# A change to a kernel

A Trainium2 kernel in Tile. Each change is traced through the code before it is run; then its result is given, and at the end why.

## The inputs

From the reference program:

~~~python
D_MODEL = 1024
BATCH = 1
SEQ = 256
DEPTH = 2
CHUNK = 64
Q_BLOCK = 128
ATTN_HEADS = 4
ATTN_WIDTH = D_MODEL // 2
ATTN_HEAD_DIM = ATTN_WIDTH // (2 * ATTN_HEADS)
POOL_WINDOWS = (2, 4, 8, 16)
POOL_GROUPS = len(POOL_WINDOWS)
POOL_WIDTH = D_MODEL // 4
POOL_GROUP_DIM = POOL_WIDTH // POOL_GROUPS
LRU_WIDTH = D_MODEL // 4
LRU_BLOCKS = 4
LRU_BLOCK_DIM = LRU_WIDTH // LRU_BLOCKS
LRU_C = 8.0
CONV_WIDTH = 4
MIX_WIDTH = ATTN_WIDTH + POOL_WIDTH + LRU_WIDTH
IN_WIDTH = 3 * ATTN_WIDTH + POOL_WIDTH + 2 * LRU_WIDTH
IN_SPLITS = (ATTN_WIDTH, 2 * ATTN_WIDTH, 3 * ATTN_WIDTH,
             3 * ATTN_WIDTH + POOL_WIDTH, 3 * ATTN_WIDTH + POOL_WIDTH + LRU_WIDTH)
D_FF = ((8 * D_MODEL // 3 + 127) // 128) * 128
N_EXPERTS = 8
TOP_K = 2
MOE_BLOCK = 256
LN_EPS = 1e-5
HEAD_NORM_EPS = 1e-5
kernel_name = 'hybrid_diffattn_pool_rglru_moe_deepnorm'
~~~

The reference program's inputs, by name, type and shape:

~~~text
x: float32 [1, 256, 1024]
w_in: float32 [2, 1024, 2304]
w_out: float32 [2, 1024, 1024]
attn_lambda: float32 [2, 4, 64]
attn_subln_g: float32 [2, 128]
pool_w: float32 [2, 4, 64, 64]
pool_scale: float32 [2, 256]
conv_w: float32 [2, 4, 256]
conv_b: float32 [2, 256]
lru_wa: float32 [2, 4, 64, 64]
lru_ba: float32 [2, 256]
lru_wi: float32 [2, 4, 64, 64]
lru_bi: float32 [2, 256]
lru_lambda: float32 [2, 256]
ln1_g: float32 [2, 1024]
ln1_b: float32 [2, 1024]
ln2_g: float32 [2, 1024]
ln2_b: float32 [2, 1024]
ffn_w_gate: float32 [1, 1024, 2816]
ffn_w_up: float32 [1, 1024, 2816]
ffn_w_down: float32 [1, 2816, 1024]
router_w: float32 [1, 1024, 8]
moe_w_gate: float32 [1, 8, 1024, 2816]
moe_w_up: float32 [1, 8, 1024, 2816]
moe_w_down: float32 [1, 8, 2816, 1024]
~~~

## The kernel

This version passes the check below.

~~~python
import math
from contextlib import ExitStack, nullcontext
import concourse.bass as bass
from concourse import mybir
from concourse._compat import with_exitstack
from concourse.masks import make_identity
F32 = mybir.dt.float32
F32R = mybir.dt.float32r
I32 = mybir.dt.int32
AF = mybir.ActivationFunctionType
ALU = mybir.AluOpType
AX = mybir.AxisListType
PSUM = bass.MemoryType.PSUM
P = 128
T = 256
NT = T // P
D = 1024
KD = D // P
DEPTH = 2
HEADS = 4
HD = 64
ATT = 512
LRU_C = 8.0
DFF = 2816
NE = 8
LN_EPS = 1e-5
HEAD_EPS = 1e-5
ALPHA = (2.0 * DEPTH) ** 0.25
NEG = -1.0e30
FC = 512
RAW_BUFS = 7
MORE_BUFS = 4
SPLIT_BUFS = 6
def bcast_rows(ap, offset, n):
    return bass.AP(tensor=ap.tensor, offset=ap.offset + offset, ap=[[0, P], [1, n]])
@with_exitstack
def trunk(ctx, tc, x, w_in, w_out, col_params, row_params, block_params,
          ln1_g, ln1_b, ln2_g, ln2_b, ffn_w_gate, ffn_w_up, ffn_w_down,
          router_w, moe_w_gate, moe_w_up, moe_w_down, out):
    nc = tc.nc
    vec, act, gp, pe = nc.vector, nc.scalar, nc.gpsimd, nc.tensor
    const = ctx.enter_context(tc.tile_pool(name="const", bufs=1))
    rawp = ctx.enter_context(tc.tile_pool(name="rawp", bufs=RAW_BUFS))
    hip = ctx.enter_context(tc.tile_pool(name="hip", bufs=SPLIT_BUFS))
    lop = ctx.enter_context(tc.tile_pool(name="lop", bufs=SPLIT_BUFS))
    dense = ctx.enter_context(ExitStack())
    mid = dense.enter_context(tc.tile_pool(name="mid", bufs=1))
    accp = dense.enter_context(tc.tile_pool(name="accp", bufs=4, space=PSUM))
    mmp = dense.enter_context(tc.tile_pool(name="mmp", bufs=3, space=PSUM))
    tpp = dense.enter_context(tc.tile_pool(name="tpp", bufs=1, space=PSUM))
    rings = [rawp] * RAW_BUFS
    taken = [0]
    def raw_tile(shape):
        pool = rings[taken[0] % len(rings)]
        taken[0] += 1
        raw = pool.tile(shape, F32, tag="raw", name="raw")
        return raw
    def weight(src, halves=False):
        _, na, nb = src.shape
        raw = raw_tile([P, na, nb])
        for s in (slice(0, na // 2), slice(na // 2, na)) if halves else (slice(0, na),):
            nc.sync.dma_start(raw[:, s, :], src[:, s, :])
        parts = []
        for a0 in range(0, na, na // 2):
            s = slice(a0, a0 + na // 2)
            hi = hip.tile([P, na // 2, nb], F32R, tag="hi", name="hi")
            act.copy(hi, raw[:, s, :])
            lo = lop.tile([P, na // 2, nb], F32R, tag="lo", name="lo")
            vec.tensor_sub(lo, raw[:, s, :], hi.bitcast(F32))
            parts += [(hi[:, i, :], lo[:, i, :]) for i in range(na // 2)]
        return parts
    def part(w, s):
        return w[0][:, s], w[1][:, s]
    def cols(w, c0, n):
        return w[:, c0:c0 + n].rearrange("(k p) n -> p k n", p=P)
    def rows(w, k0, n):
        return w[k0 * P:(k0 + n) * P, :].rearrange("(k p) n -> p k n", p=P)
    def split_to(hi, lo, src):
        act.copy(hi, src)
        vec.tensor_sub(lo, src, hi.bitcast(F32))
    def after(instruction):
        return tc.issue_after(instruction.ins) if instruction is not None else nullcontext()
    def mm3(ps, lhs, rhs, first, last):
        (lh, ll), (rh, rl) = lhs, rhs
        pe.matmul(ps, lh, rh, start=first, stop=False)
        pe.matmul(ps, ll, rh, start=False, stop=False)
        return pe.matmul(ps, lh, rl, start=False, stop=last)
    x_nat = const.tile([P, NT, D], F32, tag="x_nat", name="x_nat")
    ident = const.tile([P, P], F32, tag="ident", name="ident")
    make_identity(nc, ident)
    NPAR = 36
    base = {nm: 16 + 4 * i for i, nm in enumerate(("conv_b", "ba", "bi", "lam", "psc"))}
    par = mid.tile([P, NPAR], F32, tag="par", name="par")
    negl = mid.tile([P, DEPTH], F32, tag="negl", name="negl")
    clam = mid.tile([P, 4], F32, tag="clam", name="clam")
    gsub = mid.tile([P, DEPTH, P], F32, tag="gsub", name="gsub")
    rt_raw = const.tile([P, KD, NE], F32, tag="rt_raw", name="rt_raw")
    cnt = mid.tile([P, 2, T], F32, tag="cnt", name="cnt")
    bd = mid.tile([P, 3, DEPTH, 2, P], F32, tag="bd", name="bd")
    def pcol(nm, l, h):
        c = base[nm] + 2 * l + h
        return par[:, c:c + 1]
    def conv_col(l, j, h):
        c = (l * 4 + j) * 2 + h
        return par[:, c:c + 1]
    expo = const.tile([P, 8], F32, tag="expo", name="expo")
    gp.memset(expo, -0.5)
    def rsqrt(dst, src, scale, eps, n):
        gp.tensor_scalar(dst, src, float(scale), float(eps), op0=ALU.mult, op1=ALU.add)
        gp.tensor_tensor(dst, dst, expo[:, :n], op=ALU.pow)
    def layer_norm(ln, xs, dst, g_t, b_t, t):
        st = ln.tile([P, 2, 6], F32, tag="st", name="st", bufs=2)
        for n in range(2):
            vec.bn_stats(st[:, n, :], xs[:, n * 512:(n + 1) * 512])
        mv = ln.tile([P, 2], F32, tag="mv", name="mv", bufs=2)
        vec.bn_aggr(mv, st.rearrange("p a b -> p (a b)"))
        rs = ln.tile([P, 1], F32, tag="rs", name="rs", bufs=2)
        rsqrt(rs, mv[:, 1:2], 1.0, LN_EPS, 1)
        for n in range(2):
            s = slice(n * 512, (n + 1) * 512)
            vec.scalar_tensor_tensor(dst[:, s], xs[:, s], mv[:, 0:1], g_t[:, s], op0=ALU.subtract, op1=ALU.mult)
            vec.scalar_tensor_tensor(dst[:, s], dst[:, s], rs, b_t[:, s], op0=ALU.mult, op1=ALU.add)
    def transposed_split(tpp, src, hi, lo, t):
        for h in range(2):
            tp = tpp.tile([P, 4, P], F32, tag="tp", name="tp")
            for k in range(4):
                pe.transpose(tp[:, k, :], src[:, (4 * h + k) * P:(4 * h + k + 1) * P], ident)
            s = (slice(None), slice(4 * h, 4 * h + 4), slice(t * P, (t + 1) * P))
            split_to(hi[s], lo[s], tp)
    def gb(g, b, l):
        g_b = raw_tile([P, 2, D])
        nc.sync.dma_start(g_b[:, 0, :], bcast_rows(g, l * D, D))
        nc.sync.dma_start(g_b[:, 1, :], bcast_rows(b, l * D, D))
        return g_b[:, 0, :], g_b[:, 1, :]
    def new_xT():
        return (mid.tile([P, KD, T], F32R, tag="xh", name="xh"), mid.tile([P, KD, T], F32R, tag="xl", name="xl"))
    def project(src, c0):
        w = weight(cols(src, c0, 256))
        ps = mmp.tile([P, 2, T], F32, tag="mm", name="mm")
        for c in range(2):
            s = slice(c * P, (c + 1) * P)
            for k in range(KD):
                mm3(ps[:, c, :], part(w[k], s), (xT[0][:, k, :], xT[1][:, k, :]), k == 0, k == KD - 1)
        return ps
    def project_rows(ps, w, t):
        tok = slice(t * P, (t + 1) * P)
        for k in range(KD):
            mm3(ps, (xT[0][:, k, tok], xT[1][:, k, tok]), w[k], k == 0, k == KD - 1)
    def tmp(i, shape, name):
        tile = mid.tile(shape, F32, tag="t%d" % i, name=name)
        return tile
    few = mid.tile([P, 16], F32, tag="few", name="few")
    gp.iota(few, pattern=[[1, 16]], base=1, channel_multiplier=0, allow_small_or_imprecise_dtypes=True)
    vec.reciprocal(few, few)
    for g, w in enumerate((2, 4, 8, 16)):
        s = slice((g % 2) * 64, (g % 2) * 64 + 64)
        gp.memset(cnt[s, g // 2, :], 1.0 / w)
        gp.tensor_copy(cnt[s, g // 2, 0:w], few[s, 0:w])
    par_rows = mid.tile([NPAR, P], F32, tag="t2", name="par_rows")
    lv = mid.tile([P, DEPTH, 2, 2, HD], F32, tag="pT", name="lv")
    gp.memset(bd, 0.0)
    gp.dma_start(par_rows, col_params)
    def load_params():
        for j in range(2):
            s = slice(j * 64, (j + 1) * 64)
            nc.sync.dma_start(bd[s, :, :, :, s].rearrange("c n l h d -> c (n l h) d"),
                              block_params.rearrange("n l (h j) c d -> j c (n l h) d", j=2)[j])
        n = DEPTH * 4 * HD
        nc.sync.dma_start(lv.rearrange("p l a b d -> p (l a b d)"), bcast_rows(row_params, 0, n))
        nc.sync.dma_start(gsub.rearrange("p l d -> p (l d)"), bcast_rows(row_params, n, DEPTH * P))
        nc.sync.dma_start(rt_raw, router_w.rearrange("o (k p) e -> p (o k) e", p=P))
    def params():
        tp = tpp.tile([P, 4, P], F32, tag="tp", name="tp")
        pe.transpose(tp[:, 0, 0:NPAR], par_rows, ident[0:NPAR, 0:NPAR])
        vec.tensor_copy(par, tp[:, 0, 0:NPAR])
        lamc = par[:, base["lam"]:base["lam"] + 4]
        sp = {k: mid.tile([P, 4], F32, tag="sp" + k, name="sp" + k) for k in "atsqp"}
        act.activation(sp["a"], lamc, AF.Abs)
        act.activation(sp["t"], sp["a"], AF.Exp, scale=-1.0)
        vec.tensor_scalar_add(sp["s"], sp["t"], 2.0)
        vec.reciprocal(sp["s"], sp["s"])
        vec.tensor_mul(sp["s"], sp["s"], sp["t"])
        vec.tensor_mul(sp["q"], sp["s"], sp["s"])
        vec.tensor_scalar_mul(sp["p"], sp["q"], 1.0 / 17)
        for n in (15, 13, 11, 9, 7, 5, 3):
            vec.scalar_tensor_tensor(sp["p"], sp["p"], 1.0 / n, sp["q"], op0=ALU.add, op1=ALU.mult)
        vec.scalar_tensor_tensor(sp["p"], sp["p"], 1.0, sp["s"], op0=ALU.add, op1=ALU.mult)
        vec.tensor_scalar(sp["t"], lamc, -1.0, 0.0, op0=ALU.mult, op1=ALU.max)
        vec.scalar_tensor_tensor(sp["p"], sp["p"], 2.0, sp["t"], op0=ALU.mult, op1=ALU.add)
        vec.tensor_scalar_mul(clam, sp["p"], -LRU_C)
    def row_forms():
        lvp = mid.tile([P, DEPTH, 2, HD], F32, tag="lvp", name="lvp")
        vec.tensor_mul(lvp, lv[:, :, :, 0, :], lv[:, :, :, 1, :])
        lvs = mid.tile([P, DEPTH, 2], F32, tag="lvs", name="lvs")
        vec.reduce_sum(lvs, lvp, axis=AX.X)
        lve = mid.tile([P, DEPTH, 2], F32, tag="lve", name="lve")
        act.activation(lve, lvs, AF.Exp)
        for l in range(DEPTH):
            lam_init = 0.8 - 0.6 * math.exp(-0.3 * l)
            vec.scalar_tensor_tensor(negl[:, l:l + 1], lve[:, l, 1:2], -lam_init, lve[:, l, 0:1],
                                     op0=ALU.add, op1=ALU.subtract)
            vec.tensor_scalar_mul(gsub[:, l, :], gsub[:, l, :], 1.0 - lam_init)
    def acc_banks():
        return [[accp.tile([P, 512], F32, tag="acc", name="acc") for n in range(2)] for t in range(NT)]
    def rows_times(pa, t, lhs, w, first, last):
        tok = slice(t * P, (t + 1) * P)
        for n in range(2):
            s = slice(n * 512, (n + 1) * 512)
            for k in range(2):
                mm = mm3(pa[t][n], (lhs[0][:, k, tok], lhs[1][:, k, tok]), part(w[k], s), first and k == 0, last and k == 1)
        return mm
    def residual_norm(pa, g_t, b_t, xs, t):
        for n in range(2):
            s = slice(n * 512, (n + 1) * 512)
            vec.scalar_tensor_tensor(xs[:, t, s], x_nat[:, t, s], ALPHA, pa[t][n], op0=ALU.mult, op1=ALU.add)
        layer_norm(const, xs[:, t, :], x_nat[:, t, :], g_t, b_t, t)
    def mixer(l, mixT, then):
        v = mid.tile([P, NT, ATT], F32, tag="v", name="v")
        if l == 0:
            nc.sync.dma_start(x_nat[:, 0, :], x[0:P, :])
        w = [weight(cols(w_in[l], 2 * ATT, 256), l == 0)]
        if l == 0:
            nc.sync.dma_start(x_nat[:, 1, :], x[P:2 * P, :])
            for t in range(NT):
                transposed_split(tpp, x_nat[:, t, :], xT[0], xT[1], t)
        w += [weight(cols(w_in[l], 2 * ATT + 256, 256))]
        for t in range(NT):
            ps = mmp.tile([P, 2, 256], F32, tag="mm", name="mm")
            for c in range(2):
                project_rows(ps[:, c, :], w[c], t)
            act.copy(v[:, t, :], ps.rearrange("p a b -> p (a b)"))
            if l == 0 and t == 0:
                params()
        ps = project(w_in[l], 1792)
        xr = tmp(0, [P, 2, 3 + T], "xr")
        gp.memset(xr[:, :, 0:3], 0.0)
        act.copy(xr[:, :, 3:], ps)
        qT = mid.tile([P, HEADS, T], F32, tag="qT", name="qT")
        kT = mid.tile([P, HEADS, T], F32, tag="kT", name="kT")
        def qk(dst, c0, c):
            act.copy(dst[:, 2 * c:2 * c + 2, :], project(w_in[l], c0 + 256 * c))
        qk(qT, 0, 0)
        if l == 0:
            load_params()
        qk(kT, ATT, 0)
        if l == 0:
            row_forms()
        xc = tmp(1, [P, 2, T], "xc")
        for h in range(2):
            vec.tensor_scalar(xc[:, h, :], xr[:, h, 0:T], conv_col(l, 0, h), pcol("conv_b", l, h),
                              op0=ALU.mult, op1=ALU.add)
            for j in range(1, 4):
                vec.scalar_tensor_tensor(xc[:, h, :], xr[:, h, j:j + T], conv_col(l, j, h), xc[:, h, :],
                                         op0=ALU.mult, op1=ALU.add)
        gates = {}
        for n, nm, b in ((1, "wa", "ba"), (2, "wi", "bi")):
            pg = mmp.tile([P, 2, T], F32, tag="mm", name="mm")
            for h in range(2):
                pe.matmul(pg[:, h, :], bd[:, n, l, h, :], xc[:, h, :], start=True, stop=True)
            gt = tmp(n + 1, [P, 2, T], "gate_" + nm)
            for h in range(2):
                act.activation(gt[:, h, :], pg[:, h, :], AF.Sigmoid, bias=pcol(b, l, h))
            gates[nm] = gt
        av = tmp(4, [P, 2, T], "av")
        th = tmp(0, [P, 2, T], "th")
        for h in range(2):
            c_ = clam[:, 2 * l + h:2 * l + h + 1]
            act.activation(av[:, h, :], gates["wa"][:, h, :], AF.Exp, scale=c_)
            act.activation(th[:, h, :], gates["wa"][:, h, :], AF.Tanh, scale=c_)
        a2 = tmp(5, [P, 2, T], "a2")
        vec.tensor_mul(a2, av, av)
        vec.scalar_tensor_tensor(a2, a2, 1.0, th, op0=ALU.add, op1=ALU.mult)
        act.activation(a2, a2, AF.Sqrt, scale=-1.0)
        vec.tensor_mul(gates["wi"], gates["wi"], xc)
        vec.tensor_mul(a2, a2, gates["wi"])
        hs = tmp(2, [P, 2, T], "hs")
        for h in range(2):
            vec.tensor_tensor_scan(hs[:, h, :], av[:, h, :], a2[:, h, :], 0.0, op0=ALU.mult, op1=ALU.add)
        ps = project(w_in[l], 2048)
        xg = tmp(0, [P, 2, T], "xg")
        act.copy(xg, ps)
        gl = tmp(1, [P, 2, T], "gl")
        vec.tensor_mul(gl, xg, xg)
        vec.tensor_scalar(gl, gl, 0.044715, 1.0, op0=ALU.mult, op1=ALU.add)
        vec.tensor_mul(gl, gl, xg)
        act.activation(gl, gl, AF.Tanh, scale=math.sqrt(2.0 / math.pi))
        vec.scalar_tensor_tensor(gl, gl, 1.0, xg, op0=ALU.add, op1=ALU.mult)
        vec.scalar_tensor_tensor(gl, gl, 0.5, hs, op0=ALU.mult, op1=ALU.mult)
        split_to(mixT[0][:, 6:8, :], mixT[1][:, 6:8, :], gl)
        qk(qT, 0, 1)
        qk(kT, ATT, 1)
        probs = []
        for b in range(NT):
            ke = (b + 1) * P
            hpb = 512 // ke
            tok = slice(b * P, (b + 1) * P)
            sc = []
            for h0 in range(0, HEADS, hpb):
                for m in range(2):
                    pt = mmp.tile([P, hpb, ke], F32, tag="mm", name="sc")
                    r = slice(m * HD, (m + 1) * HD)
                    for j in range(hpb):
                        pe.matmul(pt[:, j, :], qT[r, h0 + j, tok], kT[r, h0 + j, 0:ke], start=True, stop=True)
                    sc.append((h0, m, pt))
            nm = mid.tile([P, 2, HEADS], F32, tag="nm", name="nm")
            rs = mid.tile([P, 2, HEADS], F32, tag="rs%d" % b, name="rs_")
            pr = mid.tile([P, 2, HEADS, ke], F32, tag="pr%d" % b, name="pr")
            for h0, m, pt in sc:
                hs_ = slice(h0, h0 + hpb)
                vec.memset(pt[0:64, :, ke - 64:ke], NEG)
                vec.tensor_reduce(nm[:, m, hs_], pt, axis=AX.X, op=ALU.max)
                vec.tensor_scalar_mul(nm[:, m, hs_], nm[:, m, hs_], -(HD ** -0.5))
                for j in range(hpb):
                    act.activation(pr[:, m, h0 + j, :], pt[:, j, :], AF.Exp, bias=nm[:, m, h0 + j:h0 + j + 1],
                                   scale=HD ** -0.5, accum_out=rs[:, m, h0 + j:h0 + j + 1])
            ratio = mid.tile([P, HEADS], F32, tag="ratio", name="ratio")
            vec.reciprocal(ratio, rs[:, 1, :])
            vec.scalar_tensor_tensor(ratio, ratio, negl[:, l:l + 1], rs[:, 0, :], op0=ALU.mult, op1=ALU.mult)
            vec.reciprocal(rs[:, 0, :], rs[:, 0, :])
            for h in range(HEADS):
                vec.scalar_tensor_tensor(pr[:, 0, h, :], pr[:, 1, h, :], ratio[:, h:h + 1], pr[:, 0, h, :],
                                         op0=ALU.mult, op1=ALU.add)
            probs.append((pr, rs))
        ps = project(w_in[l], 1536)
        PAD = 16
        L = PAD + T
        up = tmp(6, [P, 2, L], "up")
        gp.memset(up[:, :, 0:PAD], 0.0)
        act.copy(up[:, :, PAD:], ps)
        s2 = tmp(0, [P, 2, L], "s2")
        s4 = tmp(1, [P, 2, L], "s4")
        s8 = tmp(3, [P, L], "s8")
        s16 = tmp(4, [P, L], "s16")
        vec.tensor_add(s2[:, :, 1:L], up[:, :, 1:L], up[:, :, 0:L - 1])
        vec.tensor_add(s4[:, :, 3:L], s2[:, :, 3:L], s2[:, :, 1:L - 2])
        vec.tensor_add(s8[:, 7:L], s4[:, 1, 7:L], s4[:, 1, 3:L - 4])
        vec.tensor_add(s16[:, 15:L], s8[:, 15:L], s8[:, 7:L - 8])
        pm = tmp(5, [P, 2, T], "pm")
        vec.tensor_mul(pm[0:64, 0, :], s2[0:64, 0, PAD:], cnt[0:64, 0, :])
        vec.tensor_mul(pm[64:, 0, :], s4[64:, 0, PAD:], cnt[64:, 0, :])
        vec.tensor_mul(pm[0:64, 1, :], s8[0:64, PAD:], cnt[0:64, 1, :])
        vec.tensor_mul(pm[64:, 1, :], s16[64:, PAD:], cnt[64:, 1, :])
        vec.tensor_sub(pm, pm, up[:, :, PAD:])
        def values(b):
            pr, rs = probs[b]
            pT = mid.tile([P, NT, HEADS, P], F32, tag="pT", name="pT")
            for kt in range(b + 1):
                tp = tpp.tile([P, HEADS, P], F32, tag="tp", name="tp")
                for h in range(HEADS):
                    pe.transpose(tp[:, h, :], pr[:, 0, h, kt * P:(kt + 1) * P], ident)
                act.copy(pT[:, kt, :, :], tp)
            po = mmp.tile([P, HEADS, P], F32, tag="mm", name="mm")
            for h in range(HEADS):
                for kt in range(b + 1):
                    pe.matmul(po[:, h, :], pT[:, kt, h, :], v[:, kt, h * P:(h + 1) * P], start=(kt == 0), stop=(kt == b))
            yo = tmp(b, [P, HEADS, P], "yo")
            sq = tmp(2, [P, P], "sq")
            ms = mid.tile([P, HEADS], F32, tag="ms%d" % b, name="ms")
            for h in range(HEADS):
                act.activation(sq, po[:, h, :], AF.Square, scale=rs[:, 0, h:h + 1], accum_out=ms[:, h:h + 1])
            rr = mid.tile([P, HEADS], F32, tag="rr%d" % b, name="rr")
            rsqrt(rr, ms, 1.0 / (2 * HD), HEAD_EPS, HEADS)
            vec.tensor_mul(rr, rr, rs[:, 0, :])
            for h in range(HEADS):
                vec.scalar_tensor_tensor(yo[:, h, :], po[:, h, :], rr[:, h:h + 1], gsub[:, l, :],
                                         op0=ALU.mult, op1=ALU.mult)
            return yo
        def turn_heads(b, yo):
            tok = slice(b * P, (b + 1) * P)
            tp = tpp.tile([P, HEADS, P], F32, tag="tp", name="tp")
            for h in range(HEADS):
                pe.transpose(tp[:, h, :], yo[:, h, :], ident)
            split_to(mixT[0][:, 0:4, tok], mixT[1][:, 0:4, tok], tp)
        def pool_linear():
            pg = mmp.tile([P, 2, T], F32, tag="mm", name="mm")
            for h in range(2):
                pe.matmul(pg[:, h, :], bd[:, 0, l, h, :], pm[:, h, :], start=True, stop=True)
            for h in range(2):
                act.activation(mixT[0][:, 4 + h, :], pg[:, h, :], AF.Copy, scale=pcol("psc", l, h))
                vec.scalar_tensor_tensor(mixT[1][:, 4 + h, :], pg[:, h, :], pcol("psc", l, h),
                                         mixT[0][:, 4 + h, :].bitcast(F32), op0=ALU.mult, op1=ALU.subtract)
        pa = acc_banks()
        lhs = lambda k0: [m[:, k0:k0 + 2, :] for m in mixT]
        yo0 = values(0)
        w = weight(rows(w_out[l], 6, 2))
        for t in range(NT):
            rows_times(pa, t, lhs(6), w, True, False)
        yo1 = values(1)
        turn_heads(0, yo0)
        pool_linear()
        g_t, b_t = gb(ln1_g, ln1_b, l)
        xs = mid.tile([P, NT, D], F32, tag="pr1", name="xs")
        blocks = (0, 2, 4)
        ws = [weight(rows(w_out[l], k0, 2)) for k0 in blocks]
        mm = None
        for t in range(NT):
            for k0, w in zip(blocks, ws):
                with after(mm if t > 0 and k0 == blocks[0] else None):
                    mm = rows_times(pa, t, lhs(k0), w, False, k0 == blocks[-1])
                if t == 0 and k0 == 2:
                    turn_heads(1, yo1)
            residual_norm(pa, g_t, b_t, xs, t)
            then(t)
    def dense_ffn(then):
        NCH = DFF // 256
        hTs = {}
        def hT_tile(j):
            ht = mid.tile([P, 2, 2, T], F32R, tag=("qT", "kT", "v", "pT")[j % 4], name="hT")
            hTs[j] = (ht[:, 0, :, :], ht[:, 1, :, :])
            return hTs[j]
        def up_part(j):
            pg = project(ffn_w_gate[0], 256 * j)
            sg = tmp(j % 2, [P, 2, T], "sg")
            act.activation(sg, pg, AF.Silu)
            pu = project(ffn_w_up[0], 256 * j)
            vec.tensor_mul(sg, pu, sg)
            split_to(*hT_tile(j), sg)
        def rows_part():
            piece = lambda i: (ffn_w_gate, ffn_w_up)[i % 2][0]
            ws = [weight(cols(piece(i), 256 * (i // 2), 256)) for i in range(3)]
            ps = {}
            for t in range(NT):
                for j in range(2):
                    ps[t, j] = mmp.tile([P, 2, 256], F32, tag="mm", name="mm")
                for i in range(3):
                    project_rows(ps[t, i // 2][:, i % 2, :], ws[i], t)
                rows_h(t, 0, ps[t, 0])
            w = weight(cols(piece(3), 256, 256))
            for t in range(NT):
                project_rows(ps[t, 1][:, 1, :], w, t)
                rows_h(t, 1, ps[t, 1])
        def rows_h(t, j, ps):
            hT = hT_tile(j) if t == 0 else hTs[j]
            sg = tmp(2 + 2 * j + t, [P, 2, P], "sg")
            act.activation(sg, ps[:, 0, :].rearrange("p (a b) -> p a b", a=2), AF.Silu)
            vec.tensor_mul(sg, ps[:, 1, :].rearrange("p (a b) -> p a b", a=2), sg)
            tp = tpp.tile([P, 2, P], F32, tag="tp", name="tp")
            for k in range(2):
                pe.transpose(tp[:, k, :], sg[:, k, :], ident)
            tok = slice(t * P, (t + 1) * P)
            split_to(hT[0][:, :, tok], hT[1][:, :, tok], tp)
        rows_part()
        pa = acc_banks()
        for j in range(2, NCH):
            up_part(j)
            if j < NCH - 1:
                w = weight(rows(ffn_w_down[0], 2 * (j - 2), 2))
                for t in range(NT):
                    rows_times(pa, t, hTs[j - 2], w, j == 2, False)
        g_t, b_t = gb(ln2_g, ln2_b, 0)
        xs = mid.tile([P, NT, D], F32, tag="pr1", name="xs")
        js = range(NCH - 3, NCH)
        ws = [weight(rows(ffn_w_down[0], 2 * j, 2)) for j in js]
        mm = None
        for t in range(NT):
            for j, w in zip(js, ws):
                with after(mm if t > 0 and j == js[0] else None):
                    mm = rows_times(pa, t, hTs[j], w, False, j == NCH - 1)
            residual_norm(pa, g_t, b_t, xs, t)
            then(t)
    def mix_tile():
        return (mid.tile([P, KD, T], F32R, tag="mixh", name="mixh"), mid.tile([P, KD, T], F32R, tag="mixl", name="mixl"))
    xT = new_xT()
    mixT = mix_tile()
    xT_next = []
    def turn_next(t):
        if t == 0:
            xT_next.extend(new_xT())
        transposed_split(tpp, x_nat[:, t, :], *xT_next, t)
    mixer(0, mixT, turn_next)
    xT, xT_next = tuple(xT_next), []
    dense_ffn(turn_next)
    xT = tuple(xT_next)
    mixT = mix_tile()
    R = lambda nm, shape, dt=F32: mid.tile(shape, dt, tag="r_" + nm, name="r_" + nm)
    ltri = R("ltri", [P, NE, NE])
    gp.memset(ltri, 1.0)
    gp.affine_select(ltri, ltri, pattern=[[1, NE], [-1, NE]], compare_op=ALU.is_gt, fill=0.0, base=0, channel_multiplier=0)
    before = R("before", [P, P])
    gp.memset(before, 1.0)
    gp.affine_select(before, before, pattern=[[1, P]], compare_op=ALU.is_gt, fill=0.0, base=0, channel_multiplier=-1)
    ones = R("ones", [P, P])
    gp.memset(ones, 1.0)
    lg = R("lg", [P, NT, NE])
    sel = R("sel", [P, NT, NE])
    place = const.tile([P, NT, NE], F32, tag="place", name="place")
    pp = []
    def route(t):
        xr_ = mid.tile([P, KD, P], F32, tag=("xh", "xl")[t], name="xr_")
        for h in range(2):
            tp = tpp.tile([P, 4, P], F32, tag="tp", name="tp")
            for k in range(4):
                pe.transpose(tp[:, k, :], x_nat[:, t, (4 * h + k) * P:(4 * h + k + 1) * P], ident)
            act.copy(xr_[:, 4 * h:4 * h + 4, :], tp)
        pl = mmp.tile([P, NE], F32, tag="mm", name="mm")
        for k in range(KD):
            pe.matmul(pl, xr_[:, k, :], rt_raw[:, k, :], start=(k == 0), stop=(k == KD - 1))
        vec.tensor_copy(lg[:, t, :], pl)
        le = lg[:, t, :, None].to_broadcast([P, NE, NE])
        lj = lg[:, t, None, :].to_broadcast([P, NE, NE])
        c1 = R("c1", [P, NE, NE])
        c2 = R("c2", [P, NE, NE])
        rank = R("rank", [P, NE])
        vec.tensor_tensor(c1, lj, le, op=ALU.is_gt)
        vec.tensor_tensor(c2, lj, le, op=ALU.is_equal)
        vec.tensor_mul(c2, c2, ltri)
        vec.tensor_add(c1, c1, c2)
        vec.reduce_sum(rank, c1, axis=AX.X)
        vec.tensor_scalar(sel[:, t, :], rank, 2.0, None, op0=ALU.is_lt)
        p_ = mmp.tile([P, NE], F32, tag="mm", name="mm")
        if t > 0:
            pe.matmul(p_, ones, sel[:, 0, :], start=True, stop=False)
        pe.matmul(p_, before, sel[:, t, :], start=(t == 0), stop=True)
        vec.scalar_tensor_tensor(place[:, t, :], p_, 1.0, sel[:, t, :], op0=ALU.add, op1=ALU.mult)
    mixer(1, mixT, route)
    pc = mmp.tile([P, NE], F32, tag="mm", name="mm")
    for t in range(NT):
        pe.matmul(pc, ones, sel[:, t, :], start=(t == 0), stop=(t == NT - 1))
    count = const.tile([P, NE + 1], I32, tag="count", name="count")
    vec.tensor_copy(count[:, 0:NE], pc)
    cmax = R("cmax", [P, 1])
    vec.tensor_reduce(cmax, pc, axis=AX.X, op=ALU.max)
    vec.tensor_copy(count[:, NE:NE + 1], cmax)
    gate = const.tile([P, NT, NE], F32, tag="gate", name="gate")
    nmx = R("nmx", [P, NT])
    vec.tensor_reduce(nmx, lg, axis=AX.X, op=ALU.max, negate=True)
    for t in range(NT):
        act.activation(gate[:, t, :], lg[:, t, :], AF.Exp, bias=nmx[:, t:t + 1])
    vec.tensor_mul(gate, gate, sel)
    den = R("den", [P, NT])
    vec.reduce_sum(den, gate, axis=AX.X)
    vec.reciprocal(den, den)
    vec.tensor_mul(gate, gate, den[:, :, None].to_broadcast([P, NT, NE]))
    dense.close()
    moe = ctx.enter_context(ExitStack())
    psA = moe.enter_context(tc.tile_pool(name="psA", bufs=4, space=PSUM))
    psB = moe.enter_context(tc.tile_pool(name="psB", bufs=2, space=PSUM))
    psC = moe.enter_context(tc.tile_pool(name="psC", bufs=1, space=PSUM))
    psD = moe.enter_context(tc.tile_pool(name="psD", bufs=1, space=PSUM))
    more = moe.enter_context(tc.tile_pool(name="more", bufs=MORE_BUFS))
    rings += [more] * MORE_BUFS
    taken[0] = 0
    mo = moe.enter_context(tc.tile_pool(name="mo", bufs=1))
    slots = mo.tile([P, P], F32, tag="slots", name="slots")
    gp.iota(slots, pattern=[[1, P]], base=1, channel_multiplier=0, allow_small_or_imprecise_dtypes=True)
    xn = (mo.tile([P, NT, D], F32R, tag="xnh", name="xnh"), mo.tile([P, NT, D], F32R, tag="xnl", name="xnl"))
    for t in range(NT):
        split_to(xn[0][:, t, :], xn[1][:, t, :], x_nat[:, t, :])
    acc = x_nat
    act.activation(acc, x_nat, AF.Copy, scale=ALPHA)
    def places(place_cols):
        O = mo.tile([P, NT, 2, P], F32R, tag="O", name="O", bufs=2)
        OT = mo.tile([P, 2, NT, P], F32R, tag="OT", name="OT", bufs=2)
        tp = psC.tile([P, 2, NT, P], F32, tag="tp", name="tp")
        for j in range(2):
            for t in range(NT):
                vec.tensor_scalar(O[:, t, j, :], slots, place_cols[:, t, j:j + 1], None, op0=ALU.is_equal)
                pe.transpose(tp[:, j, t, :], O[:, t, j, :].bitcast(F32), ident)
        act.copy(OT, tp)
        return O, OT
    def gather(O):
        xg = (mo.tile([P, KD, 2, P], F32R, tag="xgh", name="xgh"), mo.tile([P, KD, 2, P], F32R, tag="xgl", name="xgl"))
        for k in range(0, KD, 2):
            for i in range(2):
                ps = psD.tile([P, 2, 2, P], F32, tag="sg", name="ps_g")
                for j in range(2):
                    for t in range(NT):
                        pe.matmul(ps[:, j, :, :], xn[i][:, t, (k + j) * P:(k + j + 1) * P], O[:, t, :, :],
                                  start=(t == 0), stop=(t == NT - 1))
                act.copy(xg[i][:, k:k + 2, :, :], ps)
        return xg
    chunks = [(f, min(FC, DFF - f)) for f in range(0, DFF, FC)]
    def expert_weights(e):
        return [w[0][bass.ds(e, 1), :, :].rearrange("e a b -> (e a) b") for w in (moe_w_gate, moe_w_up, moe_w_down)]
    def up_part(ws, xg, j, f, n, between=None):
        pg = psA.tile([P, FC], F32, tag="gu", name="pg")
        pu = psA.tile([P, FC], F32, tag="gu", name="pu")
        kn = 2048 // n
        for k0 in range(0, KD, kn):
            if k0 + kn == KD and between is not None:
                between()
            for ps, w_ in ((pg, ws[0]), (pu, ws[1])):
                w = weight(cols(w_[k0 * P:(k0 + kn) * P, :], f, n))
                for h in range(0, kn, kn // 2):
                    ks = range(h, h + kn // 2)
                    for k in ks:
                        for i in range(2):
                            pe.matmul(ps[:, :n], xg[i][:, k0 + k, j, :], w[k][0], start=(k0 + k + i == 0), stop=False)
                    for k in ks:
                        pe.matmul(ps[:, :n], xg[0][:, k0 + k, j, :], w[k][1], start=False, stop=(k0 + k == KD - 1))
        return pg, pu
    def glu(pg, pu, n):
        sg = mo.tile([P, FC], F32, tag="sg", name="sg", bufs=2)
        act.activation(sg[:, :n], pg[:, :n], AF.Silu)
        vec.tensor_mul(sg[:, :n], pu[:, :n], sg[:, :n])
        return sg
    def turn(f, n, hh):
        nk = n // P
        tp = psC.tile([P, 4, P], F32, tag="tp", name="tp_h")
        for k in range(nk):
            pe.transpose(tp[:, k, :], hh[:, k * P:(k + 1) * P], ident)
        hT = (mo.tile([P, 4, P], F32R, tag="hTh", name="hTh", bufs=2),
              mo.tile([P, 4, P], F32R, tag="hTl", name="hTl", bufs=2))
        split_to(hT[0][:, :nk, :], hT[1][:, :nk, :], tp[:, :nk, :])
        return hT
    def down_part(ws, py, f, n, hT):
        nk = n // P
        for k0 in range(0, nk, 2):
            w = weight(rows(ws[2], f // P + k0, 2))
            for k in range(2):
                first, last = f + k0 + k == 0, f + (k0 + k + 1) * P == DFF
                halves = [(py[nn], slice(nn * 512, (nn + 1) * 512)) for nn in range(2)]
                for i in range(2):
                    for ps, s in halves:
                        pe.matmul(ps, hT[i][:, k0 + k, :], w[k][0][:, s], start=(first and i == 0), stop=False)
                for ps, s in halves:
                    pe.matmul(ps, hT[0][:, k0 + k, :], w[k][1][:, s], start=False, stop=last)
    def y_banks():
        return [psB.tile([P, 512], F32, tag="y", name="py") for n in range(2)]
    def combine(onehot, gate_cols, py):
        yh = mo.tile([P, D], F32R, tag="yh", name="yh")
        yl = mo.tile([P, D], F32R, tag="yl", name="yl")
        for n in range(2):
            s = slice(n * 512, (n + 1) * 512)
            split_to(yh[:, s], yl[:, s], py[n])
        for t in range(NT):
            for n in range(2):
                s = slice(n * 512, (n + 1) * 512)
                ps = psD.tile([P, 512], F32, tag="sg", name="ps_c")
                pe.matmul(ps, onehot[:, t, :], yh[:, s], start=True, stop=False)
                pe.matmul(ps, onehot[:, t, :], yl[:, s], start=False, stop=True)
                vec.scalar_tensor_tensor(acc[:, t, s], ps, gate_cols[:, t, :], acc[:, t, s], op0=ALU.mult, op1=ALU.add)
    pairs = {}
    def pair(e):
        if e % 2 == 0 and e < NE:
            O, OT = places(place[:, :, e:e + 2])
            pairs[e // 2] = gather(O), OT
    pair(0)
    steps = [(e, f, n) for e in range(NE) for f, n in chunks]
    prev = None
    turned = []
    for step in steps + [None]:
        now = prev
        between = lambda: turned.append(turn(*now[1:]))
        if step is not None:
            e, f, n = step
            pgu = up_part(expert_weights(e), pairs[e // 2][0], e % 2, f, n, between if now else None)
            if f + n == DFF:
                pair(e + 1)
        else:
            between()
        if now is not None:
            e1, f1, n1, _ = now
            if f1 == 0:
                py = y_banks()
            down_part(expert_weights(e1), py, f1, n1, turned.pop())
            if f1 + n1 == DFF:
                combine(pairs[e1 // 2][1][:, e1 % 2, :, :], gate[:, :, e1:e1 + 1], py)
        if step is not None:
            prev = (e, f, n, glu(*pgu, n))
    most = nc.values_load(count[0:1, NE:NE + 1], min_val=0, max_val=T)
    with tc.If(most > P):
        vec.tensor_scalar_add(slots, slots, float(P))
        with tc.For_i(0, NE, 1) as e:
            pg_e = mo.tile([P, 2, NT, 2], F32, tag="pg_e", name="pg_e")
            for j in range(2):
                vec.tensor_copy(pg_e[:, 0, :, j:j + 1], place[:, :, bass.ds(e, 1)])
                vec.tensor_copy(pg_e[:, 1, :, j:j + 1], gate[:, :, bass.ds(e, 1)])
            O, OT = places(pg_e[:, 0, :, :])
            xg = gather(O)
            ws = expert_weights(e)
            py = y_banks()
            for f, n in chunks:
                down_part(ws, py, f, n, turn(f, n, glu(*up_part(ws, xg, 0, f, n), n)))
            combine(OT[:, 0, :, :], pg_e[:, 1, :, 0:1], py)
    g_t, b_t = gb(ln2_g, ln2_b, 1)
    for t in range(NT):
        layer_norm(const, acc[:, t, :], acc[:, t, :], g_t, b_t, t)
        nc.sync.dma_start(out[t * P:(t + 1) * P, :], acc[:, t, :])
_INS = ['x', 'w_in', 'w_out', 'col_params', 'row_params', 'block_params', 'ln1_g', 'ln1_b', 'ln2_g', 'ln2_b',
        'ffn_w_gate', 'ffn_w_up', 'ffn_w_down', 'router_w', 'moe_w_gate', 'moe_w_up', 'moe_w_down']
def kernel(**inputs):
    import numpy as _np
    import concourse.bacc as _bacc
    import concourse.tile as _tile
    from concourse.bass_utils import run_bass_kernel_spmd as _run
    nc = _bacc.Bacc("TRN2", target_bir_lowering=False, num_devices=1)
    inputs = {k: _np.asarray(v) for k, v in inputs.items()}
    inputs['col_params'] = _np.concatenate([inputs[k].reshape(-1, P) for k in (
        'conv_w', 'conv_b', 'lru_ba', 'lru_bi', 'lru_lambda', 'pool_scale')])
    inputs['row_params'] = _np.concatenate([inputs[k].reshape(-1) for k in ('attn_lambda', 'attn_subln_g')])
    inputs['block_params'] = _np.stack([inputs[k] for k in ('pool_w', 'lru_wa', 'lru_wi')])
    arrays, args = {}, []
    for name in _INS:
        a = _np.ascontiguousarray(inputs[name])
        arrays[f"in_{name}_dram"] = a
        h = nc.dram_tensor(f"in_{name}_dram", a.shape, mybir.dt.from_np(a.dtype), kind="ExternalInput").ap()
        args.append(h.rearrange("b s d -> (b s) d") if name == 'x' else h)
    o = nc.dram_tensor("out_0_dram", (1, T, D), F32, kind="ExternalOutput").ap()
    args.append(o.rearrange("b s d -> (b s) d"))
    with _tile.TileContext(nc, schedule_with_timeline_sim=True) as tc:
        trunk(tc, *args)
    r = _run(nc, [arrays], core_ids=[0])
    return r.results[0]["out_0_dram"]
~~~

## The check

Each version is built for the chip and then run in the instruction-level simulator with its race detector on. The run must end, and the outputs must be finite and agree with the reference within bounds. A version can fail by a data race, a semaphore race, a deadlock, NaN or inf, wrong values, a read of memory that it has not written, or a refusal by the build. The simulator fills memory that was never written with NaN and refuses most reads of bytes that still belong to an earlier tile. Tile gives a tile its slot at its first write; tiles of one tag take their slots in the order in which the code first writes them, while other ready work may be reordered; a deadlock over slots is found when the kernel is built.

## Change 1, to the kernel above

~~~diff
--- before.py
+++ after.py
@@ -108,10 +108,11 @@
     def rsqrt(dst, src, scale, eps, n):
         gp.tensor_scalar(dst, src, float(scale), float(eps), op0=ALU.mult, op1=ALU.add)
         gp.tensor_tensor(dst, dst, expo[:, :n], op=ALU.pow)
-    def layer_norm(ln, xs, dst, g_t, b_t, t):
-        st = ln.tile([P, 2, 6], F32, tag="st", name="st", bufs=2)
-        for n in range(2):
-            vec.bn_stats(st[:, n, :], xs[:, n * 512:(n + 1) * 512])
+    def layer_norm(ln, xs, dst, g_t, b_t, st=None):
+        if st is None:
+            st = ln.tile([P, 2, 6], F32, tag="st", name="st", bufs=2)
+            for n in range(2):
+                vec.bn_stats(st[:, n, :], xs[:, n * 512:(n + 1) * 512])
         mv = ln.tile([P, 2], F32, tag="mv", name="mv", bufs=2)
         vec.bn_aggr(mv, st.rearrange("p a b -> p (a b)"))
         rs = ln.tile([P, 1], F32, tag="rs", name="rs", bufs=2)
@@ -213,7 +214,7 @@
         for n in range(2):
             s = slice(n * 512, (n + 1) * 512)
             vec.scalar_tensor_tensor(xs[:, t, s], x_nat[:, t, s], ALPHA, pa[t][n], op0=ALU.mult, op1=ALU.add)
-        layer_norm(const, xs[:, t, :], x_nat[:, t, :], g_t, b_t, t)
+        layer_norm(const, xs[:, t, :], x_nat[:, t, :], g_t, b_t)
     def mixer(l, mixT, then):
         v = mid.tile([P, NT, ATT], F32, tag="v", name="v")
         if l == 0:
@@ -615,22 +616,39 @@
                         pe.matmul(ps, hT[i][:, k0 + k, :], w[k][0][:, s], start=(first and i == 0), stop=False)
                 for ps, s in halves:
                     pe.matmul(ps, hT[0][:, k0 + k, :], w[k][1][:, s], start=False, stop=last)
+    def last_down_part(ws, py, f, hT):
+        raw = raw_tile([P, 2, D])
+        for nn in range(2):
+            s = slice(nn * 512, (nn + 1) * 512)
+            nc.sync.dma_start(raw[:, :, s], rows(ws[2], f // P, 2)[:, :, s])
+        for nn in range(2):
+            s = slice(nn * 512, (nn + 1) * 512)
+            hi = hip.tile([P, 2, 512], F32R, tag="hi", name="hi")
+            lo = lop.tile([P, 2, 512], F32R, tag="lo", name="lo")
+            split_to(hi, lo, raw[:, :, s])
+            for k in range(2):
+                mm3(py[nn], (hT[0][:, k, :], hT[1][:, k, :]), (hi[:, k, :], lo[:, k, :]), False, k == 1)
     def y_banks():
         return [psB.tile([P, 512], F32, tag="y", name="py") for n in range(2)]
-    def combine(onehot, gate_cols, py):
+    def combine(onehot, gate_cols, py, stats=None):
         yh = mo.tile([P, D], F32R, tag="yh", name="yh")
         yl = mo.tile([P, D], F32R, tag="yl", name="yl")
-        for n in range(2):
-            s = slice(n * 512, (n + 1) * 512)
-            split_to(yh[:, s], yl[:, s], py[n])
-        for t in range(NT):
+        if stats is None:
             for n in range(2):
                 s = slice(n * 512, (n + 1) * 512)
-                ps = psD.tile([P, 512], F32, tag="sg", name="ps_c")
-                pe.matmul(ps, onehot[:, t, :], yh[:, s], start=True, stop=False)
-                pe.matmul(ps, onehot[:, t, :], yl[:, s], start=False, stop=True)
-                vec.scalar_tensor_tensor(acc[:, t, s], ps, gate_cols[:, t, :], acc[:, t, s], op0=ALU.mult, op1=ALU.add)
+                split_to(yh[:, s], yl[:, s], py[n])
+        for t, n in [(t, n) for t in range(NT) for n in range(2)] if stats is None else [(t, n) for n in range(2) for t in range(NT)]:
+            s = slice(n * 512, (n + 1) * 512)
+            if stats is not None and t == 0:
+                split_to(yh[:, s], yl[:, s], py[n])
+            ps = (psD if stats is None else psA).tile([P, 512], F32, tag="sg" if stats is None else "gu", name="ps_c")
+            pe.matmul(ps, onehot[:, t, :], yh[:, s], start=True, stop=False)
+            pe.matmul(ps, onehot[:, t, :], yl[:, s], start=False, stop=True)
+            vec.scalar_tensor_tensor(acc[:, t, s], ps, gate_cols[:, t, :], acc[:, t, s], op0=ALU.mult, op1=ALU.add)
+            if stats is not None:
+                vec.bn_stats(stats[:, t, n, :], acc[:, t, s])
     pairs = {}
+    stats = mo.tile([P, NT, 2, 6], F32, tag="stats", name="stats")
     def pair(e):
         if e % 2 == 0 and e < NE:
             O, OT = places(place[:, :, e:e + 2])
@@ -653,13 +671,18 @@
             e1, f1, n1, _ = now
             if f1 == 0:
                 py = y_banks()
-            down_part(expert_weights(e1), py, f1, n1, turned.pop())
+            if step is None:
+                last_down_part(expert_weights(e1), py, f1, turned.pop())
+                g_t, b_t = gb(ln2_g, ln2_b, 1)
+            else:
+                down_part(expert_weights(e1), py, f1, n1, turned.pop())
             if f1 + n1 == DFF:
-                combine(pairs[e1 // 2][1][:, e1 % 2, :, :], gate[:, :, e1:e1 + 1], py)
+                combine(pairs[e1 // 2][1][:, e1 % 2, :, :], gate[:, :, e1:e1 + 1], py, None if step else stats)
         if step is not None:
             prev = (e, f, n, glu(*pgu, n))
     most = nc.values_load(count[0:1, NE:NE + 1], min_val=0, max_val=T)
     with tc.If(most > P):
+        rings[:] = [rawp] * RAW_BUFS
         vec.tensor_scalar_add(slots, slots, float(P))
         with tc.For_i(0, NE, 1) as e:
             pg_e = mo.tile([P, 2, NT, 2], F32, tag="pg_e", name="pg_e")
@@ -673,10 +696,14 @@
             for f, n in chunks:
                 down_part(ws, py, f, n, turn(f, n, glu(*up_part(ws, xg, 0, f, n), n)))
             combine(OT[:, 0, :, :], pg_e[:, 1, :, 0:1], py)
-    g_t, b_t = gb(ln2_g, ln2_b, 1)
+        for t in range(NT):
+            for n in range(2):
+                vec.bn_stats(stats[:, t, n, :], acc[:, t, n * 512:(n + 1) * 512])
     for t in range(NT):
-        layer_norm(const, acc[:, t, :], acc[:, t, :], g_t, b_t, t)
-        nc.sync.dma_start(out[t * P:(t + 1) * P, :], acc[:, t, :])
+        layer_norm(const, acc[:, t, :], acc[:, t, :], g_t, b_t, stats[:, t, :, :])
+        for n in range(1 + t):
+            w = D // (1 + t)
+            (nc.sync, nc.scalar)[n].dma_start(out[t * P:(t + 1) * P, n * w:(n + 1) * w], acc[:, t, n * w:(n + 1) * w])
 _INS = ['x', 'w_in', 'w_out', 'col_params', 'row_params', 'block_params', 'ln1_g', 'ln1_b', 'ln2_g', 'ln2_b',
         'ffn_w_gate', 'ffn_w_up', 'ffn_w_down', 'router_w', 'moe_w_gate', 'moe_w_up', 'moe_w_down']
 def kernel(**inputs):
@@ -698,7 +725,7 @@
         args.append(h.rearrange("b s d -> (b s) d") if name == 'x' else h)
     o = nc.dram_tensor("out_0_dram", (1, T, D), F32, kind="ExternalOutput").ap()
     args.append(o.rearrange("b s d -> (b s) d"))
-    with _tile.TileContext(nc, schedule_with_timeline_sim=True) as tc:
+    with _tile.TileContext(nc) as tc:
         trunk(tc, *args)
     r = _run(nc, [arrays], core_ids=[0])
     return r.results[0]["out_0_dram"]
~~~

### Trace

**Step 1, the diff by hunk.**
- `layer_norm` swaps `t` for an optional `st`; with `st` given, no `bn_stats` runs in it.
- `residual_norm` drops the sixth argument.
- `last_down_part` is new: one `raw` tile, two DMAs, two `hi`/`lo` pairs, `mm3` into `py[nn]`.
- `combine` gains `stats`: order n then t, PSUM from `psA` tag `gu`, `bn_stats` after each update.
- `stats` `[P, NT, 2, 6]` is new in `mo`.
- The last step calls `last_down_part`, then `gb`; `combine` gets `stats` there.
- In the If, `rings` becomes seven times `rawp`; `stats` is recomputed at its end.
- The tail uses `stats` and splits the second output store over sync and scalar.
- `schedule_with_timeline_sim=True` goes.

**Step 2, `layer_norm`.** Is a removed name still used? The old body never read `t`. `residual_norm` passes five values, so `st` is None and the pooled tile is written by two `bn_stats`. The tail passes `stats[:, t, :, :]`, shape [P, 2, 6], which `"p a b -> p (a b)"` flattens contiguously to 12. That closes.

**Step 3, `last_down_part`.** It runs with `step is None`, where `now` is (7, 2560, 256). `rows(ws[2], 20, 2)` covers rows 2560 to 2815, the last two of 22 row blocks. The raw tile is [P, 2, 1024], 8192 bytes, like the others. DMA nn writes columns 512nn to 512nn+511 for both k, and the split of half nn reads just those bytes. `hi` [P, 2, 512] is 4096 bytes, the same as the old [P, 1, 1024].

Is the accumulation flag right? `mm3(..., False, k == 1)` starts nothing; `py` was started by `down_part` at f=0 with `first and i == 0`, once per bank. Each bank receives hi·hi, lo·hi and hi·lo for k = 0 and 1, with stop on the final one. `hT[0][:, k, :]` for k = 0, 1 was written by `turn`, whose `nk` is 2. The operands are F32R in SBUF, the outputs 512 fp32 in one bank, which is the limit the Trainium skill's PSUM page gives. It computes the same sum as `down_part`.

**Step 4, `combine` with `stats`.** `None if step else stats`: a nonempty tuple gives None, so only expert 7 takes the new path. The list for stats is (0,0), (1,0), (0,1), (1,1). At t = 0 the half n of `yh`/`yl` is split before its matmuls, and t = 1 reuses it. Both halves are therefore written before being read.

Does `psA` have room? `gu` has four slots. The last `pg`, `pu` were consumed by `glu` at the end of the previous trip, so their releases precede. Four `ps_c` tiles of 512 fp32 fit four banks. Each is started with `start=True`, read by `scalar_tensor_tensor` with one PSUM input, and released. The total stays 4+2+1+1 = 8 banks.

`bn_stats` reads `acc[:, t, s]` right after that slice is updated, on the same engine. The Trainium skill's Vector page warns that program order alone does not make such a read safe; Tile tracks the read-after-write and generates the wait, since both are ordinary tile accesses outside any critical section.

**Step 5, who writes `stats` before the tail.** All four (t, n) entries are written in the last `combine`. Expert 7 is the last contribution to `acc` unless the If runs. If it runs, `acc` changes and the four `bn_stats` after the loop overwrite all entries. Either branch leaves statistics of the final `acc`.

**Step 6, space after `dense.close()`.** Bytes per partition, rounded to 32: `const` 8192+512+256+32+64+64+64+128+64+64 = 9440. `rawp` 57344, `hip` and `lop` 49152, `more` 32768. `mo`: 512+16384+4096+4096+16384+4096+8192+8192+32 = 61984, plus 96 for `stats`. The sum is 210784, against about 208 KiB. It fits by about 2,000 bytes.

**Step 7, the slot of `g_b` across the If.** Which pool holds it? Per expert, `up_part` takes 5·4+2 = 22 raw tiles and `down_part` 5·2+1 = 11, so 33. Eight experts give 264, the last being `last_down_part`'s, index 263. `gb` is index 264, and 264 % 11 = 0, so `rawp`.

Its readers are the `layer_norm` calls after the If, so it is held throughout. Inside, `rings[:] = [rawp] * RAW_BUFS` sends all 33 raw tiles of the body to that pool. Is this a deadlock? It would be if the eighth tile had to take the slot of the first of eight in strict rotation. Tile allocates slots from a free pool instead: a held slot is simply not free, and six remain. Each body tile is released by its `act.copy` and `tensor_sub`, both inside the body, so one of the six always returns. First-write order is also met, since `g_b`'s DMAs come before the If. The free-pool allocation closes it, though this is the one place where strict rotation would turn the result to D.

**Step 8, does `rings[:]` leak?** It is a Python change made at trace time, so it holds afterwards whether or not the branch runs. No `raw_tile` call follows the If. `more` is merely idle there.

**Step 9, the stores.** For t = 0, w = 1024 and one store goes on sync. For t = 1, w = 512: sync takes columns 0 to 511, scalar 512 to 1023. The ranges are disjoint, and both queues are hardware DMA queues for plain copies by the skill's DMA page. Each waits for the `scalar_tensor_tensor` writes through Tile.

**Step 10, the scheduler flag.** Dropping it can alter the order of ready work, not the dependencies. Walking the changed code in program order, `hi`, `lo`, `gu`, `y`, `yh` and `raw` all find a slot whose earlier owner's readers stand earlier in the code. What the builder's default order is does not show in the lines.

**Step 11, weighing.** No wrong index, unwritten read or illegal operand was found. The riskiest new access is `g_b`, kept in `rawp` while the loop body cycles that pool; allocation from free slots leaves it six. The forecast is a pass, with a build-time deadlock over that slot as the main alternative.

Verdict before the run: it passes the check (chance of passing: 69 in 100).

### Result

The version deadlocked.

~~~text
DeadlockException: Deadlock detected!
Tile raw_11262 (needed by I-11177, BassTileConditionalBlock from kernel.py::684) is waiting for a slot of tag 'raw' (without tag= or offset=, a tile's tag is its name) of pool 'rawp' (bufs=7); only 1 of that tag's slots is held (by raw_11134), but this control-flow block can't start until as many are free as its body uses.
If the tiles on a line above must be live at the same time, raise bufs= for their tag or give some of them another tag.
  line 728, in kernel: with _tile.TileContext(nc) as tc:
~~~

## Trying a fix

The message says that the conditional block of line 684 waits for slots of tag `raw` in `rawp`, whose `bufs` is 7, while `raw_11134` holds one. The block cannot start until as many slots are free as its body uses. Change 1 takes the final `g_b` before the If: the eight experts take 8 · 33 = 264 raw tiles, and 264 % 11 = 0 selects `rawp`. Its readers are the `layer_norm` calls after the If, so it stays live. The changed line `rings[:] = [rawp] * RAW_BUFS` gives the body's 33 raw tiles all seven slots, so six free ones do not suffice. The early `gb` sets off the fault. A repair must place `g_b` outside `rawp`. `more` fits, because the narrowed body never allocates there; a new pool would cost space.

~~~diff
--- before.py
+++ after.py
@@ -674,4 +674,5 @@
             if step is None:
                 last_down_part(expert_weights(e1), py, f1, turned.pop())
+                rings[:] = [more] * MORE_BUFS
                 g_t, b_t = gb(ln2_g, ln2_b, 1)
             else:
~~~

`g_b` now takes one of the four `more` slots, whose earlier owners are all read before the If. The body draws only on `rawp`, where all seven slots can then become free, and `stats` has its own tag. No pool grows, so the total of 210784 bytes stands. The remaining risk is a fault that the deadlock hid in the If body or the tail, or in the run itself; nothing in those lines points to one. Chance of passing: 88 in 100.

The patched version passed the check.

The pass confirms that moving `g_b` to `more` lets the conditional block start, and that the rest of the change builds and computes within bounds; the patched version was not run on a chip. The patch cures the fault for the check and gives up no part of the change. The try's "must place `g_b` outside `rawp`" is too strict: moving `gb` back behind the If would also free `rawp`, but would give up the early load. An eighth `rawp` slot needs 8192 bytes, where about 2,000 are spare, and the body's 33 raw tiles would use it too.

## Why change 1 failed

An If is scheduled as one unit: all the slots that tiles first written in its body use must be free before it starts. A tile written before the block and read after it therefore reduces what the block can get, however quickly the body releases its own tiles. The message states this rule.

Before the change, `gb` stood after the If, and every raw tile taken earlier had its last reader before the block. No raw slot was held across it, so the body could cycle through both pools.

On a chip. The build stops while the instructions are being ordered, so no program exists and nothing reaches a chip.

The trace in hindsight. Step 7 reached the right tile, pool and count, then closed wrongly with "a held slot is simply not free, and six remain". It assumed that slots are granted tile by tile within the body, so that "one of the six always returns". The contrast it drew, strict rotation against a free pool, was not the deciding question.

The sum to set down was in the printed code: seven slots needed by the block against six free. Step 8's "`more` is merely idle there" noted the free pool without asking why the held tile was not in it.

Step 6's 210784 bytes and step 7's 33, 264 and index recount correctly. Step 10's walk is false for `raw`: the readers of the tile that holds one of the slots stand after the block, not earlier in the code. Step 11 repeats step 7's error in "allocation from free slots leaves it six". On the scheduler flag, the patched version passes without it, so dropping it was not a fault of its own for this check.

To carry over. When a change moves a tile's first write ahead of a control-flow block and its last read stays after it, count that tag's slots in that pool: those the body uses plus those held across by tiles that the body does not use must not exceed `bufs`, since the block waits for all its slots before it starts.
